# A change to a kernel

A Trainium2 kernel in Tile. Each change is traced through the code before it is run; then its result is given, and at the end why.

## The inputs

From the reference program:

~~~python
D_MODEL = 1024
BATCH = 1
SEQ = 512
DEPTH = 2
N_MIXERS = 2
BLOCK_Q = 128
EPS = 1e-6
FOX_HEADS = 16
FOX_HEAD_DIM = D_MODEL // FOX_HEADS
FOX_IN = 3 * D_MODEL + FOX_HEADS
FORGET_BIAS_INIT = 3.0
MLA_HEADS = 16
MLA_Q_RANK = 384
MLA_KV_RANK = 256
MLA_NOPE_DIM = 64
MLA_ROPE_DIM = 32
MLA_V_DIM = 64
MLA_QK_DIM = MLA_NOPE_DIM + MLA_ROPE_DIM
MLA_IN = MLA_Q_RANK + MLA_KV_RANK + MLA_ROPE_DIM
ROPE_THETA = 10000.0
N_GROUPS = 4
EXPERTS_PER_GROUP = 4
N_EXPERTS = N_GROUPS * EXPERTS_PER_GROUP
TOP_K_IN_GROUP = 2
D_EXPERT = 256
N_FOX_LAYERS = (DEPTH + 1) // 2
N_MLA_LAYERS = DEPTH // 2
kernel_name = "fox_mla_hier_moe_adaln_trunk"
~~~

The reference program's inputs, by name, type and shape:

~~~text
x: float32 [1, 512, 1024]
c: float32 [1, 1024]
positions: int32 [1, 512]
w_ada: float32 [2, 1024, 6144]
b_ada: float32 [2, 6144]
mix_norm: float32 [2, 1024]
ffn_norm: float32 [2, 1024]
fox_w_in: float32 [1, 1024, 3088]
fox_b_f: float32 [1, 16]
fox_q_norm: float32 [1, 64]
fox_k_norm: float32 [1, 64]
fox_w_out: float32 [1, 1024, 1024]
mla_w_in: float32 [1, 1024, 672]
mla_q_lat_norm: float32 [1, 384]
mla_kv_lat_norm: float32 [1, 256]
mla_w_uq: float32 [1, 384, 1536]
mla_w_ukv: float32 [1, 256, 2048]
mla_q_norm: float32 [1, 96]
mla_k_norm: float32 [1, 96]
mla_w_out: float32 [1, 1024, 1024]
moe_w_grp: float32 [2, 1024, 4]
moe_b_grp: float32 [2, 4]
moe_w_rt: float32 [2, 1024, 16]
moe_b_rt: float32 [2, 16]
moe_w_gate: float32 [2, 16, 1024, 256]
moe_w_up: float32 [2, 16, 1024, 256]
moe_w_down: float32 [2, 16, 256, 1024]
~~~

## The kernel

This version passes the check below. Parts that the changes do not touch are left out, as marked.

~~~python
import math
from contextlib import ExitStack
import numpy as np
import concourse.bass as bass
import concourse.tile as tile
from concourse import mybir
F32 = mybir.dt.float32
F32R = mybir.dt.float32r
BF16 = mybir.dt.bfloat16
I32 = mybir.dt.int32
AF = mybir.ActivationFunctionType
OP = mybir.AluOpType
AX = mybir.AxisListType
PSUM = bass.MemoryType.PSUM
DRAM = bass.MemoryType.DRAM
P = 128
D = 1024
S = 512
NT = S // P
KC = D // P
H = 16
HD = 64
EPS = 1e-6
NEG = -1.0e30
N_EXP = 16
D_EXP = 256
CAP = 100
N_OVF = 10
FOX_LAG = 2
MLA_LAG = 4
QR, KVR, RD = 384, 256, 32
QKD = 96
THETA = 10000.0
XE, PLACE = 3, 4
MRAW2, MRAW3 = (2, 1), 2
NRAW, NSP = 8, 4
W0, W1, WE = ("fadg", "fadg"), ("ddgg", "ddgg"), "dddg"
GB = 16
NFIRST = 2
HPOOL = (1, 3)
POS = ((0, 1), (0, 3), (1, 1), (1, 3))
FPOS = ((1, 3), (2, 1), (2, 3), (3, 1), (3, 3))
NPRE, AHEAD = 3, 3
KEPT = (1, 0)
NEARLY = 5
LFILL, PFILL = 0, 18
PIECES, OUTP = (2, 1, 2, 1, 2, 1, 2, 1, 2, 1, 1, 0, 0, 0, 0, 0), (1,) * 16
STACK, STAG = (1, 2), "ad"
def _ap(t, offset, ap):
    return bass.AP(tensor=t.tensor, offset=t.offset + offset, ap=ap)
class Trunk:
    def __init__(self, ctx, tc, io):
        self.ctx, self.tc, self.nc, self.io = ctx, tc, tc.nc, io
    def setup(self):
        ctx, tc, nc = self.ctx, self.tc, self.nc
        pool = lambda name, bufs=1, **k: ctx.enter_context(tc.tile_pool(name=name, bufs=bufs, **k))
        self.const = pool("const")
        self.small = pool("small", 2)
        self.wraw = pool("wraw", NRAW)
        self.wsp = pool("wsp", NSP)
        self.psum = pool("psum", 1, space=PSUM)
        self.dram = pool("dram", 1, space=DRAM)
        c = self.const
        jp = self.wraw.tile([P, P], I32, name="jp", tag="wraw")
        nc.gpsimd.iota(jp, pattern=[[1, P]], base=0, channel_multiplier=-1)
        self.ident = c.tile([P, P], F32, name="ident")
        nc.vector.tensor_scalar(self.ident, jp, 0.0, None, op0=OP.is_equal)
        self.identb = c.tile([P, P], BF16, name="identb")
        nc.vector.tensor_copy(self.identb, self.ident)
        self.maskneg = c.tile([P, P], BF16, name="maskneg")
        nc.vector.tensor_scalar(self.maskneg, jp, 0.0, NEG, op0=OP.is_gt, op1=OP.mult)
        self.maskpos = c.tile([P, P], BF16, name="maskpos")
        nc.vector.tensor_scalar(self.maskpos, jp, 0.0, -NEG, op0=OP.is_gt, op1=OP.mult)
        self.ranks = [c.tile([P, P], BF16, name=f"ranks{u}") for u in range(4)]
# ... lines 75 to 78 left out
        self.prow = c.tile([P, 1], F32, name="prow")
        nc.gpsimd.iota(self.prow, pattern=[[0, 1]], base=0, channel_multiplier=1,
                       allow_small_or_imprecise_dtypes=True)
        self.first32 = c.tile([P, 1], F32, name="first32")
        nc.vector.tensor_reduce(self.first32, self.ident[:, 0:P:32], axis=AX.X, op=OP.add)
        self.eps = c.tile([P, 1], F32, name="eps")
        nc.vector.memset(self.eps, EPS)
    def ps(self, tag, shape=(P, 512)):
        bufs = {"mm": 2, "s": 2, "pt": 2, "pv": 1, "ad": 1}[tag]
        return self.psum.tile([P, 512], F32, name="ps_" + tag, tag=tag, bufs=bufs)
    def mm3(self, out, lhs, rhs, start, stop):
        mm = self.nc.tensor.matmul
        (lh, ll), (rh, rl) = lhs, rhs
        mm(out, lh, rh, start=start, stop=False)
        mm(out, lh, rl, start=False, stop=False)
        mm(out, ll, rh, start=False, stop=stop)
    def split(self, shape, src, name, eng=None, pool=None):
        hi, lo = (pool.tile(shape, F32R, name=name + a) if pool else
                  self.wsp.tile(shape, F32R, name=name + a, tag="w" + a) for a in "hl")
        self.nc.scalar.copy(hi, src)
        (eng or self.nc.vector).tensor_sub(lo, src, hi.bitcast(F32))
        return hi, lo
    def rsqrt(self, ssq, n, inv_n, name, add=None):
        nc, sm = self.nc, self.small
        y = sm.tile([P, n], F32, name="rsy" + name)
        nc.scalar.activation(y, ssq, AF.Ln, bias=self.eps if add is None else add, scale=inv_n)
        nc.scalar.activation(y, y, AF.Exp, scale=-0.5)
        v = sm.tile([P, n], F32, name="rsv" + name)
        nc.vector.tensor_scalar(v, ssq, inv_n, EPS if add is None else add, op0=OP.mult, op1=OP.add)
        t = sm.tile([P, n], F32, name="rst" + name)
        nc.vector.tensor_mul(t, y, y)
        nc.vector.scalar_tensor_tensor(t, t, -0.5, v, op0=OP.mult, op1=OP.mult)
        nc.vector.scalar_tensor_tensor(y, t, 1.5, y, op0=OP.add, op1=OP.mult)
        return y
    def exp_ln(self, after):
        with self.tc.issue_after(after.ins):
            p = self.nc.scalar.preload_act_table_set("natural_log_exp_and_others")
        return self.tc.issue_after(p.ins)
    def cond(self):
        nc, c = self.nc, self.const
        cc = c.tile([P, KC], F32, name="ccol")
        nc.sync.dma_start(cc, _ap(self.io["c"], 0, [[1, P], [P, KC]]))
        cs = c.tile([P, KC], F32, name="csil")
        nc.scalar.activation(cs, cc, AF.Silu)
        self.crep = c.tile([P, KC, 32], F32, name="crep")
        nc.vector.tensor_copy(self.crep, cs.unsqueeze(2).to_broadcast([P, KC, 32]))
    def ada_load(self, i, pair, k):
        out = []
        for u in range(2):
            w = self.wraw.tile([P, D], F32, name="wraw", tag="wraw")
            self.nc.sync.dma_start(w, _ap(self.io["w_ada"], i * D * 6 * D + k * P * 6 * D + (2 * pair + u) * D,
                                          [[6 * D, P], [1, D]]))
            out.append(w)
        return out
    def advance(self, work):
        while work:
            if next(work[0], self) is not self:
                return
            work.pop(0)
    def ada(self, i, pair, rows):
        nc, sm = self.nc, self.small
        bias, norm = (self.wraw.tile([P, 512], F32, name=f"ab{u}", tag="wraw") for u in range(2))
# ... lines 141 to 145 left out
        p = self.ps("ad")
        nxt = self.ada_load(i, pair, 0)
# ... lines 148 to 155 left out
        out = sm.tile([P, 512], F32, name="arows", bufs=1)
# ... lines 157 to 160 left out
        rows[i, pair] = self.dram.tile([4, 512], F32, name=f"arows{i}{pair}")
        nc.sync.dma_start(rows[i, pair], out[0:P:32, :])
    def ada_first(self, pool):
        nc = self.nc
        bias, norm = (pool.tile([P, 2, 256], F32, name=f"ab{u}") for u in range(2))
        for half in range(2):
# ... lines 167 to 171 left out
            for k in range(KC):
                w = self.wraw.tile([P, 2, 512], F32, name="wraw", tag="wraw")
# ... lines 174 to 180 left out
            rows = pool.tile([P, 256], F32, name=f"arows{half}")
# ... lines 182 to 187 left out
            col = pool.tile([P, 2, 2, 2], F32, name=f"acol{half}")
            nc.vector.tensor_copy(col.rearrange("p u q c -> p c (u q)"), t[:, :, 0:P:32])
            yield col
    def bcast(self, pool, rows, u, name):
        t = pool.tile([P, D], F32, name=name)
        self.nc.sync.dma_start(t[0:1, :], _ap(rows, u * D, [[0, 1], [1, D]]))
        self.nc.gpsimd.partition_broadcast(t, t[0:1, :])
        return t
    def rms(self, xt, junk, table=False):
        nc = self.nc
        ssq = self.small.tile([P, 1], F32, name="xss")
        sq = nc.scalar.activation(junk, xt, AF.Square, accum_out=ssq)
        with self.exp_ln(sq) if table else ExitStack():
            return self.rsqrt(ssq, 1, 1.0 / D, "x")
    def transposed(self, h, tags=("pt", "pt")):
        for half in range(2):
            p = self.ps(tags[half]).rearrange("p (k t) -> p k t", k=4)
            for k in range(4):
                self.nc.tensor.transpose(p[:, k, :], h[:, (half * 4 + k) * P:(half * 4 + k + 1) * P], self.ident)
            yield half, p
    def columns(self, pool, rows, u, name):
        t = pool.tile([P, KC], F32, name=name)
        self.nc.sync.dma_start(t, _ap(rows, u * D, [[1, P], [P, KC]]))
        return t
    def first_load(self, pool, x):
        out = [pool.tile([P, D], F32, name=f"xl{t}") for t in range(NT)]
        for t in range(NT):
            self.nc.sync.dma_start(out[t], x[t * P:(t + 1) * P, :])
        return out
    def first_rows(self, pool, x, hT, begin):
        nc = self.nc
        xnT = pool.tile([P, KC, S], F32, name="xnT")
        ada = self.ada_first(pool)
        for t in range(NT):
            xt = x[t]
            xn = pool.tile([P, D], F32, name="xn", tag="xn", bufs=2)
# ... lines 224 to 241 left out
    def pt_tiles(self, pool, n):
        nc = self.nc
        out = []
        for b in range(n):
            pair = tuple(pool.tile([P, 13, P], F32R, name=f"pt{x}{b}") for x in "hl")
            for x in pair:
                nc.vector.tensor_single_scalar(x[:, 11, :], self.ident, 0.0, op=OP.mult)
            out.append(pair)
        return out
    def softmax(self, pool, sp, i, negc):
        nc = self.nc
        n = (i + 1) * P
        pr = pool.tile([P, 512], F32, name="prob", tag="prob", bufs=self.nprob)
        st = self.small.tile([P, 3], F32, name="smx", bufs=6)
# ... lines 256 to 266 left out
    def prob_T(self, pr, i, PT):
        nc = self.nc
        p = self.ps("pt").rearrange("p (j t) -> p j t", j=4)
        for j in range(i + 1):
            nc.tensor.transpose(p[:, j, :], pr[:, j * P:(j + 1) * P], self.ident)
        sl = (slice(None), slice(i, 4 * i + 1, 3), slice(None))
        nc.scalar.copy(PT[0][sl], p[:, :i + 1, :])
        nc.vector.tensor_sub(PT[1][sl], p[:, :i + 1, :], PT[0][sl].bitcast(F32))
    def pipeline(self, steps, lag):
        late = []
        for first, second in steps:
            late.append((second, first()))
            if len(late) > lag:
                f, r = late.pop(0)
                f(r)
        for f, r in late:
            f(r)
    def pv(self, pool, V2, PT, h, hl, oT):
        nc = self.nc
        p = self.ps("pv")
        for j in range(NT):
            lo = min(j * P, 256)
            for x in range(2):
                nc.tensor.matmul(p[:, lo:512], V2(j, hl),
                                 PT[x][:, 3 * j + lo // P:3 * j + 4, :].rearrange("p a t -> p (a t)"),
                                 start=(j == 0 and x == 0), stop=(j == NT - 1 and x == 1))
        up = pool.tile([HD, 512], F32, name="pvup", tag="pvup", bufs=1)
        nc.scalar.copy(up, p[HD:2 * HD, :])
        nc.vector.tensor_add(oT[h // 4][(h % 2) * HD:(h % 2 + 1) * HD, h // 2 % 2, :], p[0:HD, :], up)
    def scores(self, sp, i, passes, mask):
        nc = self.nc
        nn = max((i + 1) * P, 256)
        for a, (q, k) in enumerate(passes):
            nc.tensor.matmul(sp[:, :nn], q[:, i * P:(i + 1) * P], k[:, :nn], start=(a == 0), stop=False)
        nc.tensor.matmul(sp[:, i * P:(i + 1) * P], self.identb, mask, start=False, stop=True)
    def forget_weights(self, pool):
        nc, io = self.nc, self.io
        W = 3 * D + H
        wf = self.wraw.tile([P, KC, 64], F32, name="wf", tag="wraw")
        nc.vector.memset(wf[:, :, H:], 0.0)
        nc.sync.dma_start(wf[:, :, 0:H], _ap(io["fox_w_in"], 3 * D, [[W, P], [P * W, KC], [1, H]]))
        wfs = pool.tile([P, KC, 48], F32R, name="wfs")
        nc.scalar.copy(wfs[:, :, 0:32], wf[:, :, 0:32])
        nc.vector.tensor_sub(wfs[:, :, 32:48], wf[:, :, 0:H], wfs[:, :, 0:H].bitcast(F32))
        return wfs
    def forget(self, p, pool):
        nc, io = self.nc, self.io
        fz = self.wraw.tile([H, 2, 512], F32, name="fz", tag="wraw")
        z, e = (fz[:, u, :] for u in range(2))
        l, one = (pool.tile([P, 512], F32, name="prob", tag="prob", bufs=self.nprob)[:H, :] for _ in range(2))
# ... lines 317 to 324 left out
        cumd = self.dram.tile([H, S], F32, name="cumd")
        nc.sync.dma_start(cumd, z)
        return cumd
    def fox_const(self):
        nc, c, io = self.nc, self.const, self.io
        self.foxg, self.bf = c.tile([P, 2], F32, name="foxg"), c.tile([H, 1], F32, name="bf")
        for u in range(2):
            nc.sync.dma_start(self.foxg[:, u:u + 1],
                              _ap(io[("fox_q_norm", "fox_k_norm")[u]], 0, [[0, 2], [1, HD], [1, 1]]))
        nc.vector.tensor_single_scalar(self.foxg[:, 0:1], self.foxg[:, 0:1], HD ** -0.5, op=OP.mult)
        nc.sync.dma_start(self.bf, _ap(io["fox_b_f"], 0, [[1, H], [1, 1]]))
    def fox_begin(self, hT, pool):
        nc = self.nc
        mm = nc.tensor.matmul
        ps = [self.ps("mm" if t < 2 else "s") for t in range(NT)]
        f = self.ps("ad")
        ws, wfs = {}, None
        def rows(t, ks):
            for k in ks:
                self.mm3(ps[t][:, :384], [x[:, k, t * P:(t + 1) * P] for x in hT], ws[k], k == 0, k == KC - 1)
        def gates(ks):
            for k in ks:
                for x in range(2):
                    mm(f[:48, :], wfs[:, k, :], hT[x][:, k, :], start=(k == 0 and x == 0), stop=(k == KC - 1 and x == 1))
# ... lines 349 to 365 left out
    def fox_weights(self, pr, units=range(4)):
        W = 3 * D + H
        out = []
        for u in units:
            raw = self.wraw.tile([P, 2, 3, P], F32, name="wraw", tag="wraw")
            for k in range(2):
                self.nc.sync.dma_start(raw[:, k], _ap(self.io["fox_w_in"], (2 * u + k) * P * W + pr * P,
                                                      [[W, P], [D, 3], [1, P]]))
            hi, lo = self.split([P, 2, 384], raw.rearrange("p k a f -> p k (a f)"), "wq")
            out += [(hi[:, k, :], lo[:, k, :]) for k in range(2)]
        return out
    def fox_proj(self, ws, hT, t):
        ts = slice(t * P, t * P + P)
        p = self.ps("mm")
        for k in range(KC):
            self.mm3(p[:, :384], [x[:, k, ts] for x in hT], ws[k], k == 0, k == KC - 1)
        return p
    def fox_norm(self, p, t, qn, V2, pool):
        nc, sm = self.nc, self.small
        qk = p[:, :256].rearrange("p (h d) -> p h d", d=HD)
        sq = pool.tile([P, 4, HD], F32, name="sq", tag="sq", bufs=1)
        nc.scalar.activation(sq, qk, AF.Square)
        ssq = sm.tile([P, 4], F32, name="ssq")
# ... lines 389 to 395 left out
    def fox_stack(self, qn, g2, pool, slots):
        nc = self.nc
        QS, KH = (slots.tile([P, 2, 512], F32R, name=n, tag=n, bufs=2) for n in ("QS", "KH"))
        KL = pool.tile([P, 512], F32R, name="KL", tag="KL", bufs=2)
# ... lines 400 to 414 left out
    def fox(self, hT, begun, oT, pool, slots, fills):
# ... lines 416 to 418 left out
        def proj(pr, product):
            qn = slots.tile([P, NT, 256], F32, name="qn", tag="qn", bufs=1)
            V2 = slots.tile([P, NT, 2, 2 * HD], F32R, name="V2", tag="V2", bufs=3)
            yield None
            for t in range(NT):
                self.fox_norm(product(t), t, qn, V2, pool)
                yield None
            yield self.fox_stack(qn, self.foxg, pool, slots), V2
        def attend(pr, st, fill):
            (QS, KH, KL), V2 = st
            for e in range(2):
                h = 2 * pr + e
                a = slice(e * HD, (e + 1) * HD)
                negc = pool.tile([P, 512], F32, name="negc", tag="negc", bufs=1)
                nc.sync.dma_start(negc, _ap(cumd, h * S, [[0, P], [1, S]]))
                PT = PTs[h % len(PTs)]
                for i in range(NT):
                    def first(i=i, e=e, a=a, negc=negc):
                        sp = self.ps("s")
                        self.scores(sp, i, [(QS[:, e, :], KH[:, e, :]), (QS[a, e, :], KL[a, :])], self.maskneg)
                        r = self.softmax(pool, sp, i, negc)
                        fill(4 * e + i)
                        return r
                    def second(pr_, i=i, e=e, h=h, PT=PT):
                        self.prob_T(pr_, i, PT)
                        if i == NT - 1:
                            self.pv(pool, lambda j, a: V2[:, j, a, :], PT, h, e, oT)
# ... lines 446 to 448 left out
        state = {0: [x for x in proj(0, ps.__getitem__)][-1]}
        def steps():
            for pr in range(H // 2):
                nxt = None
                if pr + 1 < H // 2:
                    ws = self.fox_weights(pr + 1) if pr else early
                    nxt = proj(pr + 1, lambda t, ws=ws: self.fox_proj(ws, hT, t))
                    next(nxt)
                def fill(n, nxt=nxt, pr=pr):
                    if nxt and n % 2 == 0:
                        next(nxt)
                    if nxt and n == 6:
                        state[pr + 1] = next(nxt)
                    if n % 2 and pr > 0:
                        self.advance(fills)
                yield from attend(pr, state.pop(pr), fill)
        self.pipeline(steps(), FOX_LAG)
    def rope_tables(self, pool):
        nc, io = self.nc, self.io
        pi = pool.tile([P, NT], I32, name="posi")
        nc.sync.dma_start(pi, _ap(io["positions"], 0, [[1, P], [P, NT]]))
        pf = pool.tile([P, NT], F32, name="posf")
        nc.vector.tensor_copy(pf, pi)
        half = RD // 2
        inv = pool.tile([P, half], F32, name="invf")
# ... lines 474 to 477 left out
        ang = pool.tile([P, NT, half], F32, name="ang")
        nc.vector.tensor_mul(ang, pf.unsqueeze(2).to_broadcast([P, NT, half]),
                             inv.unsqueeze(1).to_broadcast([P, NT, half]))
        k = pool.tile([P, NT, half], F32, name="angk")
# ... lines 482 to 491 left out
        sin = pool.tile([P, NT, half], F32, name="sin")
        nc.scalar.activation(sin, ang, AF.Sin)
        cos = pool.tile([P, NT, half], F32, name="cos")
# ... lines 495 to 498 left out
    def mla_prep(self, tables, pool, tmp):
# ... lines 500 to 503 left out
        for u, name in enumerate(("mla_q_norm", "mla_k_norm")):
            sc = -(QKD ** -0.5) if u == 0 else 1.0
            row = tmp.tile([P, RD], F32, name=f"mgr{u}")
# ... lines 507 to 509 left out
            col = pool.tile([QKD, 1], F32, name=f"mgc{u}")
# ... lines 511 to 514 left out
            T = [pool.tile([P, NT, 2, half], F32, name=f"mt{u}{v}") for v in range(2)]
# ... lines 516 to 522 left out
    def rope(self, pool, x, n, T, eng):
        half = RD // 2
        t = pool.tile([P, n, 2, half], F32, name="ropet", tag="ropet", bufs=1)
        eng.tensor_mul(t[:, :, 0, :], x[:, :, 1, :], T[1][:, :, 0, :])
        eng.tensor_mul(t[:, :, 1, :], x[:, :, 0, :], T[1][:, :, 1, :])
        eng.tensor_mul(x, x, T[0])
        return eng.tensor_add(x, x, t)
    def mla_begin(self, rows, ring):
        nc = self.nc
        W = QR + KVR + RD
        SH, G = self.columns(self.const, rows, 0, "SH1"), self.columns(self.const, rows, 1, "G1")
        shd = self.dram.tile([1, W], F32, name="shd")
        out = []
        for c0, n, per in ((0, QR, 2), (QR, KVR + RD, 3)):
            ps = self.ps("pv")
            raws, ws = [], []
            for k0 in range(0, KC, per):
                kn = min(per, KC - k0)
                raw = ring.tile([P, kn, n], F32, name="wraw") if c0 == 0 else \
                    self.wraw.tile([P, kn, n], F32, name="wraw", tag="wraw")
# ... lines 543 to 550 left out
            r = self.small.tile([P, 512], F32, name="arows", bufs=1)
# ... lines 552 to 558 left out
    def gain_split(self, part, G, pool, **bufs):
        nc = self.nc
        raw, k0, kn, n = part
        hi, lo = (pool.tile([P, kn, n], F32R, name="wl" + a, tag="w" + a, **bufs) for a in "hl")
        for a in range(kn):
            g = G[:, k0 + a:k0 + a + 1]
            nc.scalar.activation(hi[:, a, :], raw[:, a, :], AF.Copy, scale=g)
            nc.vector.scalar_tensor_tensor(lo[:, a, :], raw[:, a, :], g, hi[:, a, :].bitcast(F32),
                                           op0=OP.mult, op1=OP.subtract)
        return [(hi[:, a, :], lo[:, a, :]) for a in range(kn)]
    def mla_latents(self, x, xs, kept, begun, lat, pool, slots, fills):
        nc, sm, io = self.nc, self.small, self.io
        (wq, wkv), G, shd = begun
        cqT, kvT = ([slots.tile([P, 2, 512], F32R, name=f"{n}{a}", tag="lt", bufs=5) for a in range(r // P)]
                    for n, r in (("cqT", QR), ("kvT", KVR)))
        kr = lat.tile([P, NT, RD], F32, name="kr")
        krs = lat.tile([P, NT], F32, name="krs")
        hT = tuple(pool.tile([P, KC, S], F32R, name="xT" + a) for a in "hl")
# ... lines 577 to 579 left out
        for t in range(NT):
# ... lines 581 to 583 left out
            for c in range(2):
                cs = slice(c * 512, (c + 1) * 512)
                p = self.ps("s")
                mm = [(oh[:, t * P:(t + 1) * P], y[:, cs]) for oh, parts in kept for y in parts]
                for n, (a, b) in enumerate(mm):
                    nc.tensor.matmul(p, a, b, start=(n == 0), stop=(n == len(mm) - 1))
                nc.vector.tensor_add(xt[:, cs], xt[:, cs], p)
            nc.sync.dma_start(x[t * P:(t + 1) * P, :], xt)
# ... lines 592 to 595 left out
            ri = lat.tile([P, 1], F32, name=f"xr{t}")
            junk = pool.tile([P, D], BF16, name="sq", tag="sq", bufs=1)
            nc.vector.tensor_copy(ri, self.rms(xt, junk, t == 0))
            rs.append(ri)
        for c0, n, dst, gname, rank in ((0, QR, cqT, "mla_q_lat_norm", QR),
                                        (QR, KVR + RD, kvT, "mla_kv_lat_norm", KVR)):
            gain = pool.tile([P, rank], F32, name=f"latg{c0}")
            nc.sync.dma_start(gain, _ap(io[gname], 0, [[0, P], [1, rank]]))
            shb = pool.tile([P, n], F32, name=f"shb{c0}")
            nc.sync.dma_start(shb, _ap(shd, c0, [[0, P], [1, n]]))
            ws = wq if c0 == 0 else [w for part in wkv for w in self.gain_split(part, G, pool, bufs=3)]
            for t in range(NT):
                ts = slice(t * P, t * P + P)
                p = self.ps("mm")
                for k in range(KC):
                    self.mm3(p[:, :n], [x[:, k, ts] for x in hT], ws[k], k == 0, k == KC - 1)
                pr = pool.tile([P, 384], F32, name="lpr", tag="lpr", bufs=2)
                nc.vector.scalar_tensor_tensor(pr[:, :n], p[:, :n], rs[t], shb, op0=OP.mult, op1=OP.add)
                sq = pool.tile([P, 512], F32, name="sq", tag="sq", bufs=1)
                ssq = sm.tile([P, 1], F32, name="lss")
                nc.scalar.activation(sq[:, :rank], pr[:, :rank], AF.Square, accum_out=ssq)
                r = self.rsqrt(ssq, 1, 1.0 / rank, "l")
                cn = pool.tile([P, 384], F32, name="cn", tag="cn", bufs=2)
                nc.vector.scalar_tensor_tensor(cn[:, :rank], pr[:, :rank], r, gain, op0=OP.mult, op1=OP.mult)
                if rank == KVR:
                    nc.gpsimd.tensor_copy(kr[:, t, :], pr[:, KVR:KVR + RD])
                    nc.scalar.activation(sq[:, :RD], pr[:, KVR:KVR + RD], AF.Square, accum_out=krs[:, t:t + 1])
                m = rank // P
# ... lines 624 to 630 left out
    def mla_weights(self, g, eng):
        nc, io = self.nc, self.io
        WQ, WK = H * QKD, H * 2 * HD
        wq = []
        for k0, kn in ((0, 2), (2, 1)):
            raw = self.wraw.tile([P, kn, 384], F32, name="wraw", tag="wraw")
            nc.sync.dma_start(raw, _ap(io["mla_w_uq"], k0 * P * WQ + g * 384, [[WQ, P], [P * WQ, kn], [1, 384]]))
            hi, lo = self.split([P, kn, 384], raw, "wq", eng)
            wq += [(hi[:, a, :], lo[:, a, :]) for a in range(kn)]
        raw = self.wraw.tile([P, 2, 512], F32, name="wraw", tag="wraw")
        nc.sync.dma_start(raw, _ap(io["mla_w_ukv"], g * 512, [[WK, P], [P * WK, 2], [1, 512]]))
        hi, lo = self.split([P, 2, 512], raw, "wkv", eng)
        return wq, [(hi[:, a, :], lo[:, a, :]) for a in range(2)]
    def mla_proj(self, ws, latents, Tq, t, qn, kn, V2, lat, eng, tag):
        nc, sm = self.nc, self.small
        cqT, kvT, kr, krs = latents
        wq, wk = ws
        half = RD // 2
        ts = slice(t * P, t * P + P)
        pq = self.ps("mm")
        for k in range(3):
            self.mm3(pq[:, :384], [cqT[k][:, x, ts] for x in range(2)], wq[k], k == 0, k == 2)
            if k:
                yield
        nc.scalar.copy(qn, pq[:, :384].rearrange("p (h d) -> p h d", d=QKD))
        pk = self.ps(tag)
        for k in range(2):
            self.mm3(pk, [kvT[k][:, x, ts] for x in range(2)], wk[k], k == 0, k == 1)
            if k == 0:
                yield
        pk = pk.rearrange("p (h d) -> p h d", d=2 * HD)
        nc.scalar.copy(V2[:, :, 0:HD], pk[:, :, HD:])
        nc.scalar.copy(kn[:, :, 0:HD], pk[:, :, 0:HD])
        nc.vector.tensor_sub(V2[:, :, HD:], pk[:, :, HD:], V2[:, :, 0:HD].bitcast(F32))
        sq = lat.tile([P, 4, QKD + HD], F32, name="sq", tag="sq", bufs=1)
        nc.scalar.activation(sq[:, :, 0:QKD], qn, AF.Square)
        nc.scalar.activation(sq[:, :, QKD:], kn[:, :, 0:HD], AF.Square)
        ssq = sm.tile([P, 8], F32, name="ssq")
        nc.vector.tensor_reduce(ssq[:, 0:4], sq[:, :, 0:QKD], axis=AX.X, op=OP.add)
        nc.vector.tensor_reduce(ssq[:, 4:8], sq[:, :, QKD:], axis=AX.X, op=OP.add)
        nc.vector.tensor_scalar(ssq[:, 4:8], ssq[:, 4:8], krs[:, t:t + 1], None, op0=OP.add)
        r = self.rsqrt(ssq, 8, 1.0 / QKD, "q")
        eng.tensor_mul(qn, qn, r[:, 0:4].unsqueeze(2).to_broadcast([P, 4, QKD]))
        eng.tensor_mul(kn[:, :, 0:HD], kn[:, :, 0:HD], r[:, 4:8].unsqueeze(2).to_broadcast([P, 4, HD]))
        eng.tensor_mul(kn[:, :, HD:], kr[:, t, :].unsqueeze(1).to_broadcast([P, 4, RD]),
                             r[:, 4:8].unsqueeze(2).to_broadcast([P, 4, RD]))
        self.last_rope = self.rope(lat, qn[:, :, HD:].rearrange("p h (a f) -> p h a f", a=2), 4,
                  [x[:, t].unsqueeze(1).to_broadcast([P, 4, 2, half]) for x in Tq], eng)
        yield
    def mla(self, latents, prep, oT, lat, pool, slots, fills, ahead):
        nc = self.nc
        kr = latents[2]
        (Tq, gq), (Tk, gk) = prep
        self.rope(lat, kr.rearrange("p t (a f) -> p t a f", a=2), NT, Tk, nc.vector)
        PTs = self.pt_tiles(pool, 2)
        self.nprob = MLA_LAG
        def proj(ws, engs, tag, place, out):
            for t in range(NT):
                qn, kn = (place.tile([P, 4, QKD], F32, name=n, tag=n, bufs=4) for n in ("qn", "kn"))
                if t % 2 == 0:
                    V4 = slots.tile([P, 2, 4, 2 * HD], F32R, name="V2", tag="V2", bufs=4)
                out += [(qn, kn, V4[:, t % 2])]
                yield from self.mla_proj(ws, latents, Tq, t, qn, kn, V4[:, t % 2], lat, engs[t % len(engs)], tag)
        def stack(h, u, tag):
            p = self.ps(tag)
            for t in range(NT):
                nc.tensor.transpose(p[:QKD, t * P:(t + 1) * P], state[h // 4][t][u][:, h % 4, :], self.ident)
            hi, lo = (pool.tile([QKD, 512], F32R, name=f"T{u}{a}", tag=f"T{u}{a}", bufs=2) for a in "hl")
            gain = (gq, gk)[u]
            nc.scalar.activation(hi, p[:QKD, :], AF.Copy, scale=gain)
            nc.vector.scalar_tensor_tensor(lo, p[:QKD, :], gain, hi.bitcast(F32), op0=OP.mult, op1=OP.subtract)
            stacks[h, u] = hi, lo
        state, stacks, probs = {0: []}, {}, {}
        for _ in proj(self.mla_weights(0, nc.vector), (nc.vector, nc.gpsimd), "s", lat, state[0]):
            pass
        with self.after(self.last_rope):
            weights = {1: self.mla_weights(1, nc.vector)}
        for _ in range(PFILL):
            self.advance(fills)
        for u in range(2):
            stack(0, u, "mm")
        def item(n):
            h, i = divmod(n, NT)
            (qh, ql), (kh, kl) = stacks[h, 0], stacks[h, 1]
            sp = self.ps("s")
            self.scores(sp, i, [(ql, kh), (qh, kl), (qh, kh)], self.maskpos)
            probs[n] = self.softmax(pool, sp, i, None)
            for u in range(2):
                if STACK[u] == i and h + 1 < H:
                    stack(h + 1, u, STAG)
        work = iter(())
        with self.tc.manual_schedule(engines={mybir.EngineType.PE}):
            for n in range(H * NT + MLA_LAG + 1):
                g, m = divmod(n, 4 * NT)
                if n < H * NT:
                    if m == 0 and g < 3:
                        state[g + 1] = []
                        work = proj(weights.pop(g + 1), (nc.gpsimd,), "mm", pool if g % 2 == 0 else lat, state[g + 1])
                    elif m == 0:
                        work = ahead
                    item(n)
                    for _ in range((PIECES if g < 3 else OUTP)[m]):
                        next(work, None)
                    if m == 12 and g < 2:
                        weights[g + 2] = self.mla_weights(g + 2, nc.gpsimd)
                n -= MLA_LAG
                if 0 <= n < H * NT:
                    h, i = divmod(n, NT)
                    self.prob_T(probs.pop(n), i, PTs[h % 2])
                n -= 1
                if n >= 0 and n % NT == NT - 1:
                    h = n // NT
                    self.pv(pool, lambda j, a: state[h // 4][j][2][:, a, :], PTs[h % 2], h, h % 4, oT)
        for _ in work:
            pass
    def split_o(self, oT, k, hi, lo):
        o = oT[k // 2][:, k % 2, :]
        self.nc.scalar.copy(hi, o)
        self.nc.vector.tensor_sub(lo, o, hi.bitcast(F32))
        return hi, lo
    def out_weights(self, wsrc, c):
        ws = []
        for u in range(4):
            raw = self.wraw.tile([P, 2, 512], F32, name="wraw", tag="wraw")
            self.nc.sync.dma_start(raw, _ap(wsrc, 2 * u * P * D + c * 512, [[D, P], [P * D, 2], [1, 512]]))
            parts = self.split([P, 2, 512], raw, "wo", self.nc.gpsimd if u % 2 else None)
            ws += [tuple(x[:, k, :] for x in parts) for k in range(2)]
        return ws
    def out_products(self, p, oS, ws, t, ks):
        for k in ks:
            self.mm3(p, [x[:, t * P:(t + 1) * P] for x in oS[k]], ws[k], k == 0, k == KC - 1)
    def out_begin(self, oT, wsrc, slots, out):
        oS, ws, ps = out
        oS += [self.split_o(oT, k, *(u[:, x, :] for x in range(2)))
               for k, u in enumerate(slots.tile([P, 2, S], F32R, name="oS", tag="lt", bufs=5) for _ in range(NEARLY))]
        ws += self.out_weights(wsrc, 0)
        yield
        for t, tag in enumerate(("mm", "mm", "ad")):
            ps.append(self.ps(tag))
            for k in range(NEARLY):
                self.out_products(ps[t], oS, ws, t, (k,))
                yield
    def proj_out(self, pool, oS, ws, ps, wsrc, g1, x_in, after, finish):
        nc = self.nc
        x = [pool.tile([P, D], F32, name=f"x{t}") for t in range(NT)]
# ... lines 776 to 778 left out
        for c in range(2):
# ... lines 780 to 782 left out
            for t in range(NT):
                begun = c == 0 and t < len(ps)
                p = ps[t] if begun else self.ps("mm")
                self.out_products(p, oS, ws, t, range(NEARLY if begun else 0, KC))
                if c == 1 and t == NT - 1:
                    next(last)
                y = pool.tile([P, 512], F32, name="yo", tag="yo", bufs=2)
                nc.vector.tensor_mul(y, p, g1[:, cs])
                (nc.gpsimd if c == 0 else nc.vector).tensor_add(x[t][:, cs], x[t][:, cs], y)
                if c == 1:
                    after(t, x[t]) if t < NT - 1 else next(last)
    def moe_const(self):
        nc, c = self.nc, self.const
        self.aux = c.tile([P, NT, N_EXP, 4], BF16, name="aux")
# ... lines 797 to 799 left out
        self.beats = c.tile([P, 4, 4], F32, name="beats")
# ... lines 801 to 805 left out
        self.i16 = c.tile([P, N_EXP], F32, name="i16")
        nc.gpsimd.iota(self.i16, pattern=[[1, N_EXP]], base=0, channel_multiplier=0,
                       allow_small_or_imprecise_dtypes=True)
        self.one16 = c.tile([P, N_EXP], F32, name="one16")
        nc.vector.memset(self.one16, 1.0)
        self.slot0 = c.tile([P, CAP], BF16, name="slot0")
        nc.gpsimd.iota(self.slot0, pattern=[[1, CAP]], base=0, channel_multiplier=0,
                       allow_small_or_imprecise_dtypes=True)
        row = c.tile([1, P], BF16, name="tokp")
        nc.gpsimd.iota(row, pattern=[[1, P]], base=0, channel_multiplier=0, allow_small_or_imprecise_dtypes=True)
        self.toks = []
        for sign, ones in ((-1.0, self.ranks[2]), (1.0, self.ranks[0])):
            base = c.tile([1, NT, N_EXP], BF16, name=f"tok{sign}")
# ... lines 819 to 822 left out
    def router_weights(self, layer, SH, G, pool):
        nc, io = self.nc, self.io
        NR = 4 + N_EXP
        raw = pool.tile([P, KC, NR], F32, name="wr")
# ... lines 827 to 829 left out
        bias = pool.tile([1, NR], F32, name="br")
        nc.sync.dma_start(bias[:, 0:4], _ap(io["moe_b_grp"], layer * 4, [[0, 1], [1, 4]]))
        nc.sync.dma_start(bias[:, 4:], _ap(io["moe_b_rt"], layer * N_EXP, [[0, 1], [1, N_EXP]]))
        w = pool.tile([P, KC, NR], F32, name="wrg")
# ... lines 834 to 838 left out
        b = pool.tile([P, NR], F32, name="brb")
        nc.gpsimd.partition_broadcast(b, bias)
        return w, b
    def moe_token(self, x, G, SH, wr, lg, t, pool):
        nc = self.nc
        w, b = wr
        xT = pool.tile([P, KC, P], F32, name="xTr", tag="xTr", bufs=2)
# ... lines 846 to 850 left out
        r = self.rms(x, pool.tile([P, D], BF16, name="hj", tag="hj"))
# ... lines 852 to 857 left out
    def moe_last(self, x, G, SH, wr, lg, pool):
# ... lines 859 to 863 left out
        ssq = self.small.tile([P, 2], F32, name="xs2")
        h, r = [], None
        for half in range(2):
            cs = slice(half * 512, half * 512 + 512)
            h.append(pool.tile([P, 512], F32, name="hh", tag="yo", bufs=2))
            xT = pool.tile([P, KC, P], F32, name="xTr", tag="xTr", bufs=2) if half else \
                pool.tile([P, k4, P], F32, name="xTl", tag="hj")
# ... lines 871 to 892 left out
    def dispatch(self, lg, mp, pool, tmp):
        nc = self.nc
        V = nc.vector
        T = lambda name, shape, dt=F32: pool.tile(list(shape), dt, name=name)
# ... lines 897 to 901 left out
        d, before = tmp.tile(b5, F32, name="rd"), T("rbf", [P, 5 * NT, 4])
# ... lines 903 to 913 left out
        before = before.rearrange("p (t g) j -> p t g j", t=NT)
# ... lines 915 to 926 left out
        rk = mp.tile([P, NT, N_EXP], F32, name="rk1")
# ... lines 928 to 964 left out
        nt, tm, end = T("nt", [P, N_EXP]), T("ntm", [P, N_EXP]), mp.tile([P, N_EXP], F32, name="ovend")
# ... lines 966 to 970 left out
        base = mp.tile([P, N_EXP], F32, name="ovbase")
        V.tensor_sub(base, end, nt)
        novf = mp.tile([P, 1], I32, name="novf")
        V.tensor_copy(novf, end[:, N_EXP - 1:N_EXP])
        yield end, base, novf
    def slots(self, rk, aux, pool, name, bufs=1):
        nc = self.nc
        V = nc.vector
        oh = pool.tile([P, NT, CAP], BF16, name="oh", tag="oh" + name, bufs=bufs)
        V.tensor_tensor(oh, self.slot0.unsqueeze(1).to_broadcast([P, NT, CAP]),
                        rk.unsqueeze(2).to_broadcast([P, NT, CAP]), op=OP.is_equal)
        q = self.picked(oh, aux)
        gi = pool.tile([CAP, 1], I32, name="gi", tag="gi" + name, bufs=GB if bufs > 1 else 1)
        self.placed = V.tensor_single_scalar(gi, q[:, 0:1], S / 2, op=OP.add)
        return gi, self.weights(q[:, 1:], pool, name, bufs) if aux.shape[-1] > 1 else None, oh
    def picked(self, oh, aux):
        n = aux.shape[-1]
        q = self.ps("pv")
        for t in range(NT):
            self.nc.tensor.matmul(q[:CAP, 0:n], oh[:, t, :], aux[:, t, :], start=(t == 0), stop=(t == NT - 1))
        return q[:CAP, 0:n]
    def weights(self, parts, pool, name, bufs=1):
        w = pool.tile([CAP, 1], F32, name="sw", tag="sw" + name, bufs=bufs)
        self.nc.vector.tensor_reduce(w, parts, axis=AX.X, op=OP.add)
        return w
    def load_up(self, gate, up, pool):
        out = []
        for u in range(4):
            raw = pool.tile([P, 2, 512], F32, name="wraw")
            for b, w in enumerate((gate, up)):
                self.nc.sync.dma_start(raw[:, :, b * 256:(b + 1) * 256],
                                       w[u * 256:(u + 1) * 256, :].rearrange("(k p) f -> p k f", p=P))
            out.append(raw)
        return out
    def load_down(self, down, pool):
        out = []
        for u in range(2):
            raw = pool.tile([P, D], F32, name="wraw", kind=1)
            self.last_down = self.nc.sync.dma_start(raw, down[u * P:(u + 1) * P, :])
            out.append(raw)
        return out
    def moe_load(self, layer, ring, raws, downs):
        wg, wu, wd = (self.io[n] for n in ("moe_w_gate", "moe_w_up", "moe_w_down"))
        for e in range(N_EXP + 1):
            if e < N_EXP:
                raws.append(self.load_up(wg[layer, e], wu[layer, e], ring))
            if e > 0:
                downs.append(self.load_down(wd[layer, e - 1], ring))
            yield
    def split_down(self, raw, held=(None, None)):
        hi, lo = (p.tile([P, D], F32R, name="wd" + x, tag="wd" + x, bufs=2) for p, x in zip(self.wdp, "hl"))
        with self.after(held[0]):
            self.nc.scalar.copy(hi, raw)
        with self.after(held[1]):
            self.nc.vector.tensor_sub(lo, raw, hi.bitcast(F32))
        return hi, lo
    def expert_split(self, raws, eng=None, pool=None):
        return [self.split([P, 2, 512], r, "we", eng, pool) for r in raws]
    def after(self, ins):
        return self.tc.issue_after(ins.ins) if ins else ExitStack()
    def gather(self, gi, xe):
        return self.nc.gpsimd.indirect_dma_start(
            out=xe, out_offset=None, in_=self.hd, in_offset=bass.IndirectOffsetOnAxis(ap=gi, axis=0),
            bounds_check=S - 1, oob_is_err=True)
    def expert_in(self, xe, pool):
        nc = self.nc
        xT = tuple(pool.tile([P, KC, CAP], F32R, name="xT" + x, tag="xT" + x, bufs=2) for x in "hl")
# ... lines 1038 to 1047 left out
    def expert_up(self, ws, xT, w, pool):
        nc = self.nc
        p = self.ps("s")[:CAP]
        for k in range(KC):
            self.mm3(p, [x[:, k, :] for x in xT], [x[:, k % 2, :] for x in ws[k // 2]], k == 0, k == KC - 1)
        a = pool.tile([CAP, D_EXP], F32, name="sil", tag="sil", bufs=2)
        nc.scalar.activation(a, p[:, 0:D_EXP], AF.Silu)
        nc.vector.scalar_tensor_tensor(a, a, w, p[:, D_EXP:], op0=OP.mult, op1=OP.mult)
        return a
    def expert_down(self, a, ws, gi, g2, pool, keep=False):
        nc = self.nc
        q = self.ps("ad")[:, 0:D_EXP].rearrange("p (k t) -> p k t", k=2)[:, :, :CAP]
        for k in range(2):
            nc.tensor.transpose(q[:, k, :], a[:, k * P:(k + 1) * P], self.ident[:CAP, :CAP])
        ws, parts = ws
        hT = pool.tile([P, 2, CAP], F32, name="hT", tag="hT", bufs=2)
        nc.scalar.copy(hT, q)
        hs = tuple(pool.tile([P, CAP], F32R, name="hs" + x, tag="hs" + x, bufs=2) for x in "hl")
        nc.scalar.copy(hs[0], q[:, 0, :])
        nc.vector.tensor_sub(hs[1], q[:, 0, :], hs[0].bitcast(F32))
        y = pool.tile([CAP, D], F32, name="ye", tag="ye", bufs=2)
        for c in range(2):
            cs = slice(c * 512, (c + 1) * 512)
            p = self.ps("mm")[:CAP]
# ... lines 1072 to 1074 left out
        if keep:
            parts = tuple(self.wraw.tile([CAP, D], F32R, name="yk" + x, tag="wraw") for x in "hl")
# ... lines 1077 to 1084 left out
    def moe(self, lay, rk, g2, loads, raws, downs, xp, kept):
        gi, oh, w, xes, xT, mid, at = {}, {}, {}, {}, {}, {}, {}
        if KEPT[lay]:
            row = xp.tile([CAP, S], BF16, name="row")
            self.nc.gpsimd.iota(row, pattern=[[1, S]], base=-S // 2, channel_multiplier=0,
                                allow_small_or_imprecise_dtypes=True)
        def place(e, n=4):
            if e < N_EXP:
                gi[e], w[e], oh[e] = self.slots(rk[:, :, e], self.aux[:, :, e, 0:n], xp, "", PLACE + 2)
                if e >= N_EXP - KEPT[lay]:
                    at[e] = xp.tile([CAP, 1], F32, name="at", tag="at", bufs=KEPT[lay])
                    self.nc.vector.tensor_single_scalar(at[e], gi[e], -S / 2, op=OP.add)
        def fetch(e):
            if e < N_EXP:
                xes[e] = xp.tile([CAP, D], F32, name="xe", tag="xe", bufs=XE)
                self.gathered = self.gather(gi[e], xes[e])
# ... lines 1101 to 1114 left out
        f = ep.tile([CAP, PLACE], F32, name="sw0")
# ... lines 1116 to 1118 left out
        ws = {0: []}
# ... lines 1120 to 1122 left out
        for e in range(N_EXP + 1):
# ... lines 1124 to 1137 left out
            if e > 0:
                parts = self.split_down(downs[e - 1][0], held if e < 3 else (None, None))
                k = self.expert_down(mid[e - 1], (downs[e - 1], parts), gi[e - 1], g2, ep, e - 1 in at)
                if k:
                    if not kept:
                        to = self.wraw.tile([CAP, KEPT[lay], S], F32R, name="to", tag="wraw")
# ... lines 1144 to 1146 left out
    def overflow(self, layer, rk1, end, base, novf, g2, xp, mp, raw, sp):
        nc, tc, io = self.nc, self.tc, self.io
        V = nc.vector
        n = nc.values_load(novf[0:1, 0:1], min_val=0, max_val=N_OVF)
        with tc.If(n > 0):
            it = mp.tile([P, 1], F32, name="ovit")
            V.memset(it, 0.0)
            with tc.For_i(0, n, 1):
                T = lambda name, shape, dt=F32: mp.tile(list(shape), dt, name="ov" + name)
# ... lines 1156 to 1188 left out
                xe = xp.tile([CAP, D], F32, name="xe", tag="xe", bufs=XE)
# ... lines 1190 to 1192 left out
class Ring:
    def __init__(self, *slots):
        self.slots, self.at = list(slots), [0, 0]
    def tile(self, shape, dtype, name, kind=0):
        turn = self.slots[kind]
        pool, tag, bufs = turn[self.at[kind] % len(turn)]
        self.at[kind] += 1
        return pool.tile(shape, dtype, name=name, tag=tag, bufs=bufs)
def body(ctx, tc, io, out):
    K = Trunk(ctx, tc, io)
# ... lines 1203 to 1205 left out
    class Pool:
        def __init__(self, name, side="left"):
            self.cm = tc.tile_pool(name=name, bufs=1, side=side)
            self.pool = self.cm.__enter__()
        def close(self):
            self.cm.__exit__(None, None, None)
    rows = {}
    outs = lambda: [oo.pool.tile([P, 2, S], F32, name=f"oT{u}", tag="oT", bufs=4) for u in range(4)]
    two = lambda pool, n=KC: tuple(pool.tile([P, n, S], F32R, name="hT" + a) for a in "hl")
    x_in = x2
    for layer in range(2):
        begun_out = [], [], []
        if layer == 0:
# ... lines 1219 to 1221 left out
            with tc.tile_pool(name="nrm0", bufs=1) as nm:
# ... lines 1223 to 1230 left out
            with tc.tile_pool(name="fox", bufs=1) as fp:
                K.fox(hT, begun, oT, fp, sl.pool, [K.ada(0, 1, rows), K.ada(0, 2, rows), K.ada(1, 0, rows)])
        else:
# ... lines 1234 to 1236 left out
            with tc.tile_pool(name="lat", bufs=1) as lat:
                with tc.tile_pool(name="mlh", bufs=1) as mh:
                    fills = [K.ada(1, 1, rows), K.ada(1, 2, rows)]
                    latents = K.mla_latents(x_in, [u.rearrange("p a s -> p (a s)") for u in oT], kept, begun, lat, mh, sl.pool, fills)
                with tc.tile_pool(name="mla", bufs=1) as mp:
# ... lines 1242 to 1257 left out
        K.hd = K.dram.tile([S, D], F32, name=f"hd{layer}")
        K.xd = out.rearrange("b s d -> (b s) d") if layer else K.dram.tile([S, D], F32, name="xd")
        rt = Pool(f"rt{layer}", "right")
        g1 = rt.pool.tile([P, D], F32, name="g1")
# ... lines 1262 to 1265 left out
        lg = mo.pool.tile([P, NT, 4 + N_EXP], F32, name="lg")
# ... lines 1267 to 1275 left out
        for _ in range(NPRE):
# ... lines 1277 to 1280 left out
        work = K.moe(layer, rk, g2, loads, raws, downs, xe.pool, kept)
# ... lines 1282 to 1288 left out
        with tc.tile_pool(name=f"ex{layer}", bufs=1, side="right") as ex:
# ... lines 1290 to 1304 left out
_INS = ["x", "c", "positions", "w_ada", "b_ada", "mix_norm", "ffn_norm", "fox_w_in", "fox_b_f", "fox_q_norm",
# ... lines 1306 to 1308 left out
def kernel(**inputs):
# ... lines 1310 to 1313 left out
    for name in _INS:
        a = np.ascontiguousarray(inputs[name])
        arrays[f"in_{name}_dram"] = a
        io[name] = nc.dram_tensor(f"in_{name}_dram", a.shape, mybir.dt.from_np(a.dtype), kind="ExternalInput").ap()
    out = nc.dram_tensor("out_0_dram", (1, S, D), F32, kind="ExternalOutput").ap()
# ... lines 1319 to 1323 left out
~~~

## The check

Each version is built for the chip and then run in the instruction-level simulator with its race detector on. The run must end, and the outputs must be finite and agree with the reference within bounds. A version can fail by a data race, a semaphore race, a deadlock, NaN or inf, wrong values, a read of memory that it has not written, or a refusal by the build. The simulator fills memory that was never written with NaN and refuses most reads of bytes that still belong to an earlier tile. Tile gives a tile its slot at its first write; tiles of one tag take their slots in the order in which the code first writes them, while other ready work may be reordered; a deadlock over slots is found when the kernel is built. The race detector takes semaphore waits and drains, with what follows from them, as order. Queue order serves between TensorE's matmuls and transposes, except in the row-tile case below; on another engine it does not order a compute instruction's write after an earlier compute instruction's read, whatever the distance. It also counts as data races, when nothing orders them, two engines on one PSUM bank and 32-partition quadrant, reads included; two matmuls from different row tiles of one tiling mode into one bank and quadrant; and two Pool instructions in which different Q7 cores both read or both write the same 16 partitions, the cores being counted from each operand's start partition. A wait on an engine's compute instruction covers its earlier compute instructions. Most reads of SBUF or PSUM bytes last written under another tensor's name are refused, padding included.

## Change 1, to the kernel above

~~~diff
--- before.py
+++ after.py
@@ -44,7 +44,8 @@
 KEPT = (1, 0)
 NEARLY = 5
 LFILL, PFILL = 0, 18
-PIECES, OUTP = (2, 1, 2, 1, 2, 1, 2, 1, 2, 1, 1, 0, 0, 0, 0, 0), (1,) * 16
+PRE, RATE = 5, 1
+WENG = "vg"
 STACK, STAG = (1, 2), "ad"
 def _ap(t, offset, ap):
     return bass.AP(tensor=t.tensor, offset=t.offset + offset, ap=ap)
@@ -628,18 +629,18 @@
                     nc.scalar.copy(dst[a][:, 0, ts], q[:, a, :])
                     nc.vector.tensor_sub(dst[a][:, 1, ts], q[:, a, :], dst[a][:, 0, ts].bitcast(F32))
         return cqT, kvT, kr, krs
-    def mla_weights(self, g, eng):
+    def mla_weights(self, g, engs):
         nc, io = self.nc, self.io
         WQ, WK = H * QKD, H * 2 * HD
         wq = []
         for k0, kn in ((0, 2), (2, 1)):
             raw = self.wraw.tile([P, kn, 384], F32, name="wraw", tag="wraw")
             nc.sync.dma_start(raw, _ap(io["mla_w_uq"], k0 * P * WQ + g * 384, [[WQ, P], [P * WQ, kn], [1, 384]]))
-            hi, lo = self.split([P, kn, 384], raw, "wq", eng)
+            hi, lo = self.split([P, kn, 384], raw, "wq", engs[0])
             wq += [(hi[:, a, :], lo[:, a, :]) for a in range(kn)]
         raw = self.wraw.tile([P, 2, 512], F32, name="wraw", tag="wraw")
         nc.sync.dma_start(raw, _ap(io["mla_w_ukv"], g * 512, [[WK, P], [P * WK, 2], [1, 512]]))
-        hi, lo = self.split([P, 2, 512], raw, "wkv", eng)
+        hi, lo = self.split([P, 2, 512], raw, "wkv", engs[1])
         return wq, [(hi[:, a, :], lo[:, a, :]) for a in range(2)]
     def mla_proj(self, ws, latents, Tq, t, qn, kn, V2, lat, eng, tag):
         nc, sm = self.nc, self.small
@@ -684,13 +685,22 @@
         self.rope(lat, kr.rearrange("p t (a f) -> p t a f", a=2), NT, Tk, nc.vector)
         PTs = self.pt_tiles(pool, 2)
         self.nprob = MLA_LAG
-        def proj(ws, engs, tag, place, out):
+        def proj(g, ws, engs, tag):
+            state[g] = []
             for t in range(NT):
-                qn, kn = (place.tile([P, 4, QKD], F32, name=n, tag=n, bufs=4) for n in ("qn", "kn"))
+                qn, kn = ((pool if g % 2 else lat).tile([P, 4, QKD], F32, name=n, tag=n, bufs=4) for n in ("qn", "kn"))
                 if t % 2 == 0:
-                    V4 = slots.tile([P, 2, 4, 2 * HD], F32R, name="V2", tag="V2", bufs=4)
-                out += [(qn, kn, V4[:, t % 2])]
+                    V4 = self.wraw.tile([P, 2, 4, 2 * HD], F32R, name="V2", tag="wraw") if g == 2 else \
+                        slots.tile([P, 2, 4, 2 * HD], F32R, name="V2", tag="V2", bufs=4)
+                state[g] += [(qn, kn, V4[:, t % 2])]
                 yield from self.mla_proj(ws, latents, Tq, t, qn, kn, V4[:, t % 2], lat, engs[t % len(engs)], tag)
+        def stream():
+            ws = self.mla_weights(1, engs)
+            for g in range(1, 4):
+                nxt = self.mla_weights(g + 1, engs) if g < 3 else None
+                yield from proj(g, ws, (nc.gpsimd,), "mm")
+                ws = nxt
+            yield from ahead
         def stack(h, u, tag):
             p = self.ps(tag)
             for t in range(NT):
@@ -700,15 +710,13 @@
             nc.scalar.activation(hi, p[:QKD, :], AF.Copy, scale=gain)
             nc.vector.scalar_tensor_tensor(lo, p[:QKD, :], gain, hi.bitcast(F32), op0=OP.mult, op1=OP.subtract)
             stacks[h, u] = hi, lo
-        state, stacks, probs = {0: []}, {}, {}
-        for _ in proj(self.mla_weights(0, nc.vector), (nc.vector, nc.gpsimd), "s", lat, state[0]):
+        state, stacks, probs = {}, {}, {}
+        engs = [nc.vector if x == "v" else nc.gpsimd for x in WENG]
+        for _ in proj(0, self.mla_weights(0, [nc.vector] * 2), (nc.vector, nc.gpsimd), "s"):
             pass
-        with self.after(self.last_rope):
-            weights = {1: self.mla_weights(1, nc.vector)}
         for _ in range(PFILL):
             self.advance(fills)
-        for u in range(2):
-            stack(0, u, "mm")
+        work = stream()
         def item(n):
             h, i = divmod(n, NT)
             (qh, ql), (kh, kl) = stacks[h, 0], stacks[h, 1]
@@ -718,21 +726,16 @@
             for u in range(2):
                 if STACK[u] == i and h + 1 < H:
                     stack(h + 1, u, STAG)
-        work = iter(())
         with self.tc.manual_schedule(engines={mybir.EngineType.PE}):
+            for _ in range(PRE):
+                next(work)
+            for u in range(2):
+                stack(0, u, STAG)
             for n in range(H * NT + MLA_LAG + 1):
-                g, m = divmod(n, 4 * NT)
                 if n < H * NT:
-                    if m == 0 and g < 3:
-                        state[g + 1] = []
-                        work = proj(weights.pop(g + 1), (nc.gpsimd,), "mm", pool if g % 2 == 0 else lat, state[g + 1])
-                    elif m == 0:
-                        work = ahead
                     item(n)
-                    for _ in range((PIECES if g < 3 else OUTP)[m]):
+                    for _ in range(RATE):
                         next(work, None)
-                    if m == 12 and g < 2:
-                        weights[g + 2] = self.mla_weights(g + 2, nc.gpsimd)
                 n -= MLA_LAG
                 if 0 <= n < H * NT:
                     h, i = divmod(n, NT)
~~~

### Trace

1. Hunks in order.
   - Constants: `PIECES`/`OUTP` go; `PRE, RATE = 5, 1` and `WENG = "vg"` arrive.
   - `mla_weights`: `engs[0]` splits wq and `engs[1]` splits wkv (tags wh/wl, 4 slots each; raws in wraw, 8 slots).
   - `proj`: takes `g`; qn/kn sit in `pool` for odd g and `lat` for even g; V4 of g=2 moves to wraw.
   - `stream()`: chains weights 1..3, proj 1..3, then `ahead`.
   - Setup: `self.after(self.last_rope)` goes, and the stacks of head 0 change from bank tag "mm" to "ad".
   - Loop: five pieces run before item 0, then one per item.

2. Operands. WENG "vg" gives the wkv split's `tensor_sub` to gpsimd. It reads raw and hi and writes lo, all in SBUF. GpSimd cannot reach PSUM, and none is involved. V4 is 2*4*128*4 = 4096 bytes per partition, equal to a wraw slot's [P, 1024] F32. Both are legal and no space grows.

3. The removed `after` could add only issue-order edges. Data waits for the weights follow from tile accesses, so nothing is unguarded by its loss.

4. Pieces per projection. In `mla_proj`, `if k: yield` gives 2, `if k == 0: yield` gives 1, and the closing `yield` gives 1: 4 per t, 16 per g. The old PIECES also sum to 16. Number the calls of `next`: #1..#5 run before the items, and item n makes #(6+n). proj(1) ends at #16 (n=10), proj(2) at #32 (n=26), proj(3) at #48 (n=42), and #49 (n=43) enters `ahead`.

5. Is each state ready for its stack? `STACK=(1,2)`: head 4 is stacked at n=13,14, head 8 at n=29,30, head 12 at n=45,46. Calls made before these are #18, #34 and #50, past 16, 32 and 48. Head 0 uses state[0], which is traced in full. The KeyError or missing-row suspicion closes.

6. Does the weight lookahead jam wsp? weights(1) takes 3 of 4 slots of wh and wl. weights(2) takes the fourth, and its second and third wait for readers in proj(1). Those readers need only weights(1), the latents and banks. PE alone is held to code order; ScalarE and VectorE work that is ready may pass the blocked splits. The same holds at g=2; at g=3 `stream()` loads no further weights. The blocked raws hold 2 wraw slots, and V4 of g=2 adds 2, under 8. No cycle appears in the printed lines.

7. qn/kn reuse. g=2 in `lat` reuses g=0's four tiles from #17 (n=11); g=0's last stack, head 3, is at n=9,10. g=3 in `pool` starts at #33 (n=27); g=1's last stack, head 7, is at n=25,26. V2 in `slots`: g=0 and g=1 fill four, and g=3 takes g=0's, whose last `pv` (head 3) is at n=4*3+8=20. V4 of g=2 in wraw lives until `pv` of head 11, n=52; out_weights adds 4 raws, 6 in all. Each wait looks back in PE order.

8. Now `ahead`. Its construction in body is left out, but `out_begin` is the printed generator with 1+3*5 = 16 pieces, matching the old `(1,) * 16`, and it fills the `ps` list which `proj_out` continues. It formerly started at n=48. Now it starts at n=43.

9. Does it read oT early? `out_begin` first splits k=0..4, heads 0..9, through `oT[k // 2][:, k % 2, :]`. `pv` of head h is traced at n=4h+8: head 8 at 40, head 9 at 44. The split at n=43 therefore precedes head 9's write to `oT[2][64:128, 0, :]`. That is a read before the write in code order. In the old order n=48 was after 44. This would show as wrong values after a run, if the build ends.

10. Which banks does `ahead` hold? `for t, tag in enumerate(("mm", "mm", "ad"))`: #50..#54 serve t=0, #55..#59 serve t=1, and #60 runs `self.ps("ad")` and its first product. #60 is n=54. "ad" has one buffer (`"ad": 1`). This tile stays open: `proj_out` continues it with `self.out_products(p, oS, ws, t, range(NEARLY if begun else 0, KC))` and reads it with `tensor_mul(y, p, ...)`, after mla is finished.

11. Who else needs "ad" afterwards? `stack(h + 1, u, STAG)` with STAG "ad". Head 14 is stacked at h=13, n=53 and n=54, and the item precedes #60, so it is in time. Head 15 is stacked at h=14, n=57 and n=58. At n=57 the transposes write a new "ad" tile while ps[2], first written at n=54, holds the sole slot.

12. Can anything free it? ps[2]'s last reader in proj_out needs products of k=5..7, so k=7 needs oT from heads 14 and 15. Head 15 needs scores from `stacks[15, u]`, which need the "ad" slot. The cycle is: slot ad -> proj_out evacuation -> pv of head 15 -> stack of head 15 -> slot ad. Can the scheduler swap them? Tiles of one tag are first written in code order, and the PE is under manual_schedule, so ps[2]'s first product at n=54 precedes the transpose. No way out remains.

13. Check against the old code: the twelfth piece of `ahead` fell at n=48+11 = 59, just after the last stack at n=58. The count agrees with the passing version, and the new offset of five items breaks it.

14. The "mm" pair: ps[0] and ps[1] are taken from #50 on; proj(3) finished with mm at #48, and head 0's stacks now use "ad". No further user of mm appears before proj_out, so that part closes.

15. Ranking. The slot cycle on "ad" is certain on every schedule and is found while the kernel is built. The read of head 9's rows before their write would show only in a run, so it comes second. Expected: the build stops with a deadlock over the single "ad" bank.

Verdict before the run: it deadlocks (chance of passing: 3 in 100).

### Result

The version deadlocked.

~~~text
DeadlockException: Deadlock detected!
Tile wraw_10228 (needed by I-10229, InstDMACopy from kernel.py::1012) is waiting for a slot of tag 'V2' of pool 'slots1' (bufs=4); all of that tag's slots are held by V2_8575, V2_8862, wraw_10212, wraw_10214.
Tile wraw_10216 (needed by I-10217, InstDMACopy from kernel.py::1004) is waiting for a slot of tag 'lt' of pool 'slots1' (bufs=5); all of that tag's slots are held by oS_9147, oS_9150, oS_9153, oS_9156, oS_9159.
Tile woh_9880 (needed by I-9882, InstTensorCopy from kernel.py::99) is waiting for a slot of tag 'wh' of pool 'wsp' (bufs=4); all of that tag's slots are held by woh_9164, woh_9170, woh_9176, woh_9182.
Tile ps_mm_9850 (needed by I-9851, InstMatmult from kernel.py::93) is waiting for a slot of tag 'mm' of pool 'psum' (bufs=2); all of that tag's slots are held by ps_mm_9204, ps_mm_9352.
Tile wraw_10200 (needed by I-10201, InstDMACopy from kernel.py::1004) is waiting for a slot of tag 'wraw' (without tag= or offset=, a tile's tag is its name) of pool 'wraw' (bufs=8); all of that tag's slots are held by wraw_10188, wraw_10191, wraw_10194, wraw_10197, wraw_9878, wraw_9884, wraw_9890, wraw_9896.
Tile wraw_10618 (needed by I-10619, InstDMACopy from kernel.py::1012) is waiting for a slot of tag 'oT' of pool 'o1' (bufs=4); all of that tag's slots are held by oT3_6523, wraw_10496, wraw_10498, wraw_10616.
Tile ps_ad_9561 (needed by I-9562, InstMatmult from kernel.py::707) is waiting for a slot of tag 'ad' of pool 'psum' (bufs=1); all of that tag's slots are held by ps_ad_9489.
Tile prob_9555 (needed by I-9558, InstActivation from kernel.py::264) is waiting for a slot of tag 'prob' (without tag= or offset=, a tile's tag is its name) of pool 'mla' (bufs=4); all of that tag's slots are held by prob_9446, prob_9474, prob_9504, prob_9525.
If the tiles on a line above must be live at the same time, raise bufs= for their tag or give some of them another tag.
[cut]
~~~

## Trying a fix

Steps 11 and 12 found it: `ps_ad_9561`, a transpose's tile, waits for `ps_ad_9489`, the third tile of `out_begin`. The other lines, as far as the cut message shows, wait behind it. `PRE` empty pieces before `ahead` restore its start at n=48, curing step 9's early read too.

~~~diff
--- before.py
+++ after.py
@@ -701,4 +701,6 @@
                 yield from proj(g, ws, (nc.gpsimd,), "mm")
                 ws = nxt
+            for _ in range(PRE):
+                yield
             yield from ahead
         def stack(h, u, tag):
~~~

Calls #49 to #53 become empty, so `ahead` starts at #54, n=48, after `pv` of head 9 at n=44. Its third bank is taken at #65, n=59, after head 15's last stack at n=58; its sixteenth piece falls at #69, n=63. The lookahead of weights and projections stays. No tile is added. The remaining risk is a fault that only a run shows, such as one from the new wraw home of V4. Chance of passing: 88 in 100.

The patched version passed the check.

The run confirms that with `ahead` starting at n=48 the build ends and the outputs pass; the patched version was not run on a chip. That `ps_ad_9489` is `out_begin`'s third tile rests on left-out lines that build `ahead`. The patch cures the fault. It gives up the five-item earlier start of `ahead`, and keeps the streamed projections. The delay is counted for `RATE` of 1; another `RATE` would need a recount.

## Why change 1 failed

The rule that decides the case is that tiles of one tag are first written in code order, which comes from the check's terms; the single buffer comes from `"ad": 1` in `ps`. Before the change, work reached `ahead` only at `m == 0` of the last group, n=48, so one piece per item kept its hold on that bank behind head 15's stacks.

On a chip. The build stops while the instructions are being ordered, so no program exists and nothing reaches a chip.

The trace in hindsight. Steps 10 to 12 decided it, and they hold. Steps 8 and 12 rested partly on left-out lines of `body` and `proj_out`; the passing run fits them. Step 9's second fault recounts correctly, but it was not seen in a run, since the build stopped first. The patched version does not have it: the split at n=48 comes after head 9's `pv` at n=44.

To carry over. When a change moves the first write of a long-held tile earlier in code order, find where that write now falls and compare it with the first writes of the tag's other tiles that its release depends on: each of those must come before it, or find another slot of the tag that can be had without that release. Do the same for the first read of a buffer that later items still fill.
